# A change to a kernel

A Trainium2 kernel in Tile. Each change is traced through the code before it is run; then its result is given, and at the end why.

## The reference

~~~python
import math
import jax, jax.numpy as jnp
from jax import lax
import numpy as np
D_MODEL = 1024
BATCH = 1
SEQ = 2048
DEPTH = 1
GLA_HEADS = 4
GLA_DK = 64
GLA_DV = 128
GLA_QK_WIDTH = GLA_HEADS * GLA_DK
GLA_WIDTH = GLA_HEADS * GLA_DV
GATE_RANK = 16
GATE_NORMALIZER = 16.0
CHUNK = 64
CONV_WIDTH = D_MODEL // 2
CONV_GROUPS = 8
CONV_K = 3
MIX_WIDTH = GLA_WIDTH + CONV_WIDTH
D_FF = int(math.ceil(8 * D_MODEL / 3 / 256) * 256)
NORM_EPS = 1e-6
COL_Q = GLA_QK_WIDTH
COL_K = GLA_QK_WIDTH
COL_V = GLA_WIDTH
COL_G = GLA_WIDTH
COL_A = GATE_RANK
COL_CB = CONV_WIDTH
COL_CC = CONV_WIDTH
COL_CH = CONV_WIDTH
IN_COLS = COL_Q + COL_K + COL_V + COL_G + COL_A + COL_CB + COL_CC + COL_CH
kernel_name = "hymba_gla_shortconv_block"
def rmsnorm(x, g):
    xf = x.astype(jnp.float32)
    y = xf * lax.rsqrt(jnp.mean(xf * xf, axis=-1, keepdims=True) + NORM_EPS)
    return (y * g.astype(jnp.float32)).astype(x.dtype)
def gla_chunked(q, k, v, log_a):
    bsz, seq, heads, dk = q.shape
    dv = v.shape[-1]
    n_chunks = seq // CHUNK
    def to_chunks(t):
        return t.astype(jnp.float32).reshape(bsz, n_chunks, CHUNK, heads, t.shape[-1]).transpose(1, 0, 3, 2, 4)
    q, k, v, log_a = to_chunks(q), to_chunks(k), to_chunks(v), to_chunks(log_a)
    b = jnp.cumsum(log_a, axis=-2)
    b_last = b[..., -1:, :]
    q_i = q * jnp.exp(b)
    k_i = k * jnp.exp(-b)
    k_s = k * jnp.exp(b_last - b)
    causal = jnp.tril(jnp.ones((CHUNK, CHUNK), dtype=bool))
    scores = jnp.einsum('nbhck,nbhsk->nbhcs', q_i, k_i)
    scores = jnp.where(causal, scores, 0.0)
    o_intra = jnp.einsum('nbhcs,nbhsv->nbhcv', scores, v)
    chunk_kv = jnp.einsum('nbhsk,nbhsv->nbhkv', k_s, v)
    chunk_decay = jnp.exp(b_last[..., 0, :])
    def step(state, inp):
        dec, kv_c = inp
        return dec[..., None] * state + kv_c, state
    state0 = jnp.zeros((bsz, heads, dk, dv), jnp.float32)
    _, state_prev = lax.scan(step, state0, (chunk_decay, chunk_kv))
    o_inter = jnp.einsum('nbhck,nbhkv->nbhcv', q_i, state_prev)
    o = o_intra + o_inter
    return o.transpose(1, 0, 3, 2, 4).reshape(bsz, seq, heads, dv)
def causal_depthwise_conv(u, w):
    seq = u.shape[1]
    u_pad = jnp.pad(u, ((0, 0), (CONV_K - 1, 0), (0, 0)))
    y = w[0] * u_pad[:, 0:seq]
    for j in range(1, CONV_K):
        y = y + w[j] * u_pad[:, j:j + seq]
    return y
def setup_inputs(seed: int = 0) -> dict:
    key = jax.random.key(seed)
    ks = jax.random.split(key, 16)
    f32 = jnp.float32
    n = lambda k, shape, scale: (jax.random.normal(k, shape, f32) * scale)
    return {
        "x": n(ks[0], (BATCH, SEQ, D_MODEL), 1.0),
        "norm1_g": 1.0 + n(ks[1], (DEPTH, D_MODEL), 0.02),
        "w_in": n(ks[2], (DEPTH, D_MODEL, IN_COLS), D_MODEL ** -0.5),
        "w_gate_up": n(ks[3], (DEPTH, GATE_RANK, GLA_QK_WIDTH), GATE_RANK ** -0.5),
        "b_gate": n(ks[4], (DEPTH, GLA_QK_WIDTH), 0.01),
        "gla_norm_g": 1.0 + n(ks[5], (DEPTH, GLA_DV), 0.02),
        "conv_w": n(ks[6], (DEPTH, CONV_K, CONV_WIDTH), CONV_K ** -0.5),
        "w_out": n(ks[7], (DEPTH, MIX_WIDTH, D_MODEL), MIX_WIDTH ** -0.5),
        "norm2_g": 1.0 + n(ks[8], (DEPTH, D_MODEL), 0.02),
        "w_ffn_gate": n(ks[9], (DEPTH, D_MODEL, D_FF), D_MODEL ** -0.5),
        "w_ffn_up": n(ks[10], (DEPTH, D_MODEL, D_FF), D_MODEL ** -0.5),
        "w_ffn_down": n(ks[11], (DEPTH, D_FF, D_MODEL), D_FF ** -0.5),
        "norm_f_g": 1.0 + n(ks[12], (D_MODEL,), 0.02),
    }
def reference(x, norm1_g, w_in, w_gate_up, b_gate, gla_norm_g, conv_w, w_out,
              norm2_g, w_ffn_gate, w_ffn_up, w_ffn_down, norm_f_g):
    bsz, seq, _ = x.shape
    splits = np.cumsum([COL_Q, COL_K, COL_V, COL_G, COL_A, COL_CB, COL_CC])
    for l in range(DEPTH):
        h = rmsnorm(x, norm1_g[l])
        proj = h @ w_in[l]
        p_q, p_k, p_v, p_g, p_a, c_b, c_c, c_h = jnp.split(proj, splits, axis=-1)
        q = p_q.reshape(bsz, seq, GLA_HEADS, GLA_DK) * (GLA_DK ** -0.5)
        k = p_k.reshape(bsz, seq, GLA_HEADS, GLA_DK)
        v = p_v.reshape(bsz, seq, GLA_HEADS, GLA_DV)
        gate_logits = (p_a @ w_gate_up[l] + b_gate[l]).astype(jnp.float32)
        log_a = (jax.nn.log_sigmoid(gate_logits) / GATE_NORMALIZER).reshape(bsz, seq, GLA_HEADS, GLA_DK)
        o = gla_chunked(q, k, v, log_a)
        o = rmsnorm(o, gla_norm_g[l]).astype(x.dtype)
        o = o * jax.nn.silu(p_g.reshape(bsz, seq, GLA_HEADS, GLA_DV))
        o_gla = o.reshape(bsz, seq, GLA_WIDTH)
        u = c_c * c_h
        o_conv = c_b * causal_depthwise_conv(u, conv_w[l])
        mixed = jnp.concatenate([o_gla, o_conv], axis=-1) @ w_out[l]
        x = x + mixed
        h2 = rmsnorm(x, norm2_g[l])
        ffn = (jax.nn.silu(h2 @ w_ffn_gate[l]) * (h2 @ w_ffn_up[l])) @ w_ffn_down[l]
        x = x + ffn
    return rmsnorm(x, norm_f_g)
_drawn_inputs = setup_inputs
def setup_inputs(seed=0):
    import zlib
    import numpy as np
    out = dict(_drawn_inputs(seed))
    spreads = {}
    factors = {'b_gate': 8.0, 'gla_norm_g': 6.834, 'norm2_g': 4.98, 'norm_f_g': 2.887}
    for name, (base, spread) in spreads.items():
        noise = np.random.default_rng([zlib.crc32(name.encode()), seed]).standard_normal(out[name].shape)
        drawn = base * np.exp(spread * noise) if base else spread * noise
        out[name] = __import__('jax').numpy.asarray(drawn.astype(out[name].dtype))
    for name, factor in factors.items():
        out[name] = (out[name] * factor).astype(out[name].dtype)
    return out
~~~

## The kernel

This version passes the check below.

~~~python
from itertools import chain
import concourse.bass as bass
import concourse.tile as tile
from concourse import mybir
from concourse._compat import with_exitstack
from concourse.masks import make_identity
F32 = mybir.dt.float32
F32R = mybir.dt.float32r
U32 = mybir.dt.uint32
AF = mybir.ActivationFunctionType
ALU = mybir.AluOpType
PSUM = bass.MemoryType.PSUM
DRAM = bass.MemoryType.DRAM
P = 128
D = 1024
SEQ = 2048
PB = 512
NB = SEQ // PB
KD = D // P
PT = PB // P
HEADS = 4
DFF = 2816
NF = DFF // P
EPS = 1e-6
PRODUCTS = [
    ("A11", "B11"), ("S1", "T1"), ("A12", "B21"), ("S2", "T2"),
    ("S3", "T3"), ("A22", "T4"), ("S4", "B22"),
]
C_G1, C_G2, C_GF, C_BG, C_GN, C_CW = 0, 8, 16, 24, 26, 27
N_SMALL = 39
@with_exitstack
def tile_hymba_block(ctx, tc, x, xt, win, wa, wgu, wout, wffn, wdown, small, out):
    nc = tc.nc
    act, dve, pool, pe = nc.scalar, nc.vector, nc.gpsimd, nc.tensor
    def pool_of(name, bufs, **kw):
        return ctx.enter_context(tc.tile_pool(name=name, bufs=bufs, **kw))
    const = pool_of("const", 1)
    opp = pool_of("opp", 28)
    rawp = pool_of("rawp", 2)
    wqp = pool_of("wqp", 4)
    tp = pool_of("tp", 9)
    bx = pool_of("bx", 11)
    tiny = pool_of("tiny", 2)
    ps = pool_of("ps", 8, space=PSUM)
    dram = pool_of("dram", 1, space=DRAM)
    ident = const.tile([P, P], F32, name="ident")
    make_identity(nc, ident)
    ones = const.tile([P, P], F32, name="ones")
    dve.memset(ones[:], 1.0)
    mask = const.tile([P, 2, P], F32, name="mask")
    dve.memset(mask[:], 1.0)
    pool.affine_select(
        out=mask[:], in_=mask[:], compare_op=ALU.is_ge, fill=0.0, base=0,
        pattern=[[0, 2], [1, P]], channel_multiplier=-1,
    )
    one_t = ones[:, 0:1]
    sml = const.tile([P, N_SMALL], F32, name="sml")
    nc.sync.dma_start(sml[:], small)
    wgu_sb = const.tile([P, 256], F32, name="wgu_sb")
    wa_sb = const.tile([P, KD, 32], F32, name="wa_sb")
    scores = const.tile([P, HEADS, P], F32, name="scores")
    dve.memset(scores[:], 0.0)
    carry = const.tile([P, HEADS, P], F32, name="carry")
    dve.memset(carry[:], 0.0)
    state = [const.tile([P, P], F32, name=f"state{i}") for i in range(2)]
    halo = const.tile([P, 4, 2], F32, name="halo")
    dve.memset(halo[:], 0.0)
    def scratch(name, n):
        return [
            [dram.tile([P, PB], F32, name=f"{name}{b}_{i}") for i in range(n)] for b in range(NB)
        ]
    s_kq, s_d, s_v, s_g = scratch("sk", 4), scratch("sd", 2), scratch("sv", 4), scratch("sg", 4)
    s_mix, s_x1, s_act = scratch("sm", 4), scratch("sx", KD), scratch("sa", NF)
    s_gla = [dram.tile([P, HEADS, PB], F32, name=f"sgla{b}") for b in range(NB)]
    s_rb = [dram.tile([P, PB], F32, name=f"srb{b}") for b in range(NB)]
    def col(c):
        return sml[:, c : c + 1]
    def bank(name="mm"):
        return ps.tile([P, PB], F32, name=name, tag="mm")
    def tt(name):
        return tp.tile([P, PB], F32, name=name, tag="t")
    def bt(name, shape=(P, PB)):
        return bx.tile(list(shape), F32, name=name, tag="b")
    def load(dst, src):
        nc.sync.dma_start(dst, src)
    def store(dst, src):
        nc.scalar.dma_start(dst, src)
    def split(src, hi, lo):
        act.activation(hi, src, AF.Copy)
        dve.tensor_tensor(lo, src, hi.bitcast(F32), ALU.subtract)
    def rsqrt(y, v, l, y0):
        act.activation(l, v, AF.Ln)
        act.activation(y0, l, AF.Exp, scale=-0.5)
        dve.tensor_tensor(l, y0, y0, ALU.mult)
        dve.scalar_tensor_tensor(l, l, -0.5, v, ALU.mult, ALU.mult)
        dve.scalar_tensor_tensor(y, l, 1.5, y0, ALU.add, ALU.mult)
    def column_rstd(ssq, n):
        tot = bank("tot")
        pe.matmul(tot[:], ones[:], ssq[:], start=True, stop=True)
        finish_rstd(ssq, tot, n)
        return ssq
    def finish_rstd(v, tot, n):
        l, y0 = bt("l"), bt("y0")
        dve.tensor_scalar(v[:], tot[:], 1.0 / n, EPS, ALU.mult, ALU.add)
        rsqrt(v[:], v[:], l[:], y0[:])
    background = []
    pace = [0]
    def step():
        while background:
            try:
                next(background[0])
                return
            except StopIteration:
                background.pop(0)
    def tick():
        pace[0] += 1
        if pace[0] % 2 == 0:
            step()
    def drain_background(until=lambda: False):
        while background and not until():
            step()
    def split_op(src):
        o = opp.tile([P, 2, PB], F32R, name="op", tag="op")
        split(src, o[:, 0, :], o[:, 1, :])
        return o
    def build(quad):
        ops = {b: [] for _, b in PRODUCTS}
        def put(n, src):
            ops[n].append(split_op(src[:]))
        for k in range(4):
            b11 = quad(k, 0)
            put("B11", b11)
            b12 = quad(k, 1)
            t1 = bt("t1")
            pool.tensor_tensor(t1[:], b12[:], b11[:], ALU.subtract)
            put("T1", t1)
            b21 = quad(k + 4, 0)
            put("B21", b21)
            b22 = quad(k + 4, 1)
            pool.tensor_tensor(t1[:], b22[:], t1[:], ALU.subtract)
            put("T2", t1)
            pool.tensor_tensor(b12[:], b22[:], b12[:], ALU.subtract)
            put("T3", b12)
            pool.tensor_tensor(t1[:], t1[:], b21[:], ALU.subtract)
            put("T4", t1)
            put("B22", b22)
        return ops
    def build_first(quad, w):
        ops = {b: [] for _, b in PRODUCTS}
        h, o = {}, {}
        quarters = ("A11", "A12"), ("A21", "A22")
        for j in range(2):
            for r in range(2):
                o[r, j] = bank()
            for k in range(KD):
                h[k, j] = quad(k, j)
                x = split_op(h[k, j][:])
                name = ("B11", "B12")[j] if k < 4 else ("B21", "B22")[j]
                ops.setdefault(name, []).append(x)
                c = slice(k % 4 * P, (k % 4 + 1) * P)
                for r in range(2):
                    q = w[quarters[r][k // 4]]
                    pe.matmul(o[r, j][:], q[:, 0, c], x[:, 0, :], start=k == 0, stop=False)
                    pe.matmul(o[r, j][:], q[:, 0, c], x[:, 1, :], start=False, stop=False)
                    pe.matmul(o[r, j][:], q[:, 1, c], x[:, 0, :], start=False, stop=k == KD - 1)
        for k in range(4):
            t1 = bt("t1")
            b11, b12, b21, b22 = h[k, 0], h[k, 1], h[k + 4, 0], h[k + 4, 1]
            for n, y, a, b in (
                ("T1", t1, b12, b11), ("T2", t1, b22, t1), ("T3", b12, b22, b12), ("T4", t1, t1, b21)
            ):
                pool.tensor_tensor(y[:], a[:], b[:], ALU.subtract)
                ops[n].append(split_op(y[:]))
        return ops, [(r, j, o[r, j], True) for j in range(2) for r in range(2)]
    def weight_quarter(src):
        h = wqp.tile([P, 2, PB], F32R, name="wq", tag="wq")
        split(src, h[:, 0, :], h[:, 1, :])
        return h
    def raw_weights(src):
        raw = rawp.tile([P, 4, PB], F32, name="raw", tag="raw")
        load(raw[:], src)
        return raw
    def unit_weights(src):
        raw = raw_weights(src)
        a11, a12, a22, a21 = [raw[:, i, :] for i in range(4)]
        s1 = rawp.tile([P, PB], F32, name="s1", tag="s1", bufs=1)[:]
        w = {"A11": weight_quarter(a11)}
        pool.tensor_tensor(s1, a21, a22, ALU.add)
        w["S1"] = weight_quarter(s1)
        w["A12"] = weight_quarter(a12)
        pool.tensor_tensor(a21, a11, a21, ALU.subtract)
        pool.tensor_tensor(a11, s1, a11, ALU.subtract)
        w["S2"] = weight_quarter(a11)
        w["S3"] = weight_quarter(a21)
        w["A22"] = weight_quarter(a22)
        pool.tensor_tensor(a12, a12, a11, ALU.subtract)
        w["S4"] = weight_quarter(a12)
        return w
    def product_step(o, w, op, k, first):
        c = slice(k * P, (k + 1) * P)
        wh, wl = w[:, 0, c], w[:, 1, c]
        xh, xl = op[k][:, 0, :], op[k][:, 1, :]
        pe.matmul(o[:], wh, xh, start=first and k == 0, stop=False, skip_group_check=True)
        pe.matmul(o[:], wh, xl, start=False, stop=False, skip_group_check=True)
        pe.matmul(o[:], wl, xh, start=False, stop=k == 3, skip_group_check=True)
    def unit(src, ops, wide=()):
        w = unit_weights(src)
        o = [None] * 7
        def mul(i, bank_of=None):
            if i in wide:
                return
            o[i] = bank() if bank_of is None else o[bank_of]
            n, m = PRODUCTS[i]
            for k in range(4):
                product_step(o[i], w[n], ops[m], k, bank_of is None)
            tick()
        for i in wide:
            o[i] = bank()
        for k in range(4 if wide else 0):
            for i in wide:
                n, m = PRODUCTS[i]
                product_step(o[i], w[n], ops[m], k, True)
            step()
        mul(0)
        p1 = tt("p1")
        act.activation(p1[:], o[0][:], AF.Copy)
        mul(1)
        if wide:
            mul(2)
            c11 = tt("c11")
            dve.tensor_tensor(c11[:], o[2][:], p1[:], ALU.add)
        else:
            mul(2, 0)
            c11 = o[0]
        mul(3)
        u2 = tt("u2")
        dve.tensor_tensor(u2[:], o[3][:], p1[:], ALU.add)
        if wide:
            mul(4)
            dve.tensor_tensor(p1[:], u2[:], o[4][:], ALU.add)
        else:
            mul(4, 3)
            dve.tensor_tensor(p1[:], o[3][:], p1[:], ALU.add)
        c22 = tt("c22")
        dve.tensor_tensor(c22[:], o[1][:], p1[:], ALU.add)
        mul(5)
        dve.tensor_tensor(p1[:], p1[:], o[5][:], ALU.subtract)
        if wide:
            dve.tensor_tensor(u2[:], u2[:], o[1][:], ALU.add)
            mul(6)
        else:
            mul(6, 1)
        dve.tensor_tensor(u2[:], u2[:], o[6 if wide else 1][:], ALU.add)
        return [(0, 0, c11, not wide), (1, 1, c22, False), (1, 0, p1, False), (0, 1, u2, False)]
    def settled(c, in_psum):
        if not in_psum:
            return c
        s = tt("c11")
        act.activation(s[:], c[:], AF.Copy)
        return s
    def silu(c, in_psum):
        s = tt("sg") if in_psum else c
        act.activation(s[:], c[:], AF.Silu)
        return s
    rbs = {}
    def row_stats(b):
        ssq = tiny.tile([P, PT, 2], F32, name="ssq", tag="ssq")
        for t in range(PT):
            for e in range(2):
                xn = bt("xn")
                r0 = b * PB + t * P
                load(xn[:], x[r0 : r0 + P, e * PB : (e + 1) * PB])
                act.activation(xn[:], xn[:], AF.Square, accum_out=ssq[:, t, e : e + 1])
            yield
        v, l, y0 = [tiny.tile([P, PT], F32, name=n, tag=n) for n in ("msq", "rl", "ry")]
        dve.tensor_tensor(v[:], ssq[:, :, 0], ssq[:, :, 1], ALU.add)
        dve.tensor_scalar(v[:], v[:], 1.0 / D, EPS, ALU.mult, ALU.add)
        rsqrt(v[:], v[:], l[:], y0[:])
        rb_ps = bank("rb_ps")
        for t in range(PT):
            rep = tiny.tile([P, P], F32, name="rep", tag="rep")
            dve.tensor_copy(rep[:], v[:, t : t + 1].to_broadcast([P, P]))
            pe.transpose(rb_ps[:, t * P : (t + 1) * P], rep[:], ident[:])
        rb = bt("rb2")
        act.activation(rb[:], rb_ps[:], AF.Copy)
        store(s_rb[b][:], rb[:])
    raws = {}
    first_weights = {}
    def first_stats():
        for j in range(2):
            rb = tiny.tile([P, PB], F32, name="rb2", tag="rb")
            for k in range(KD):
                h = bt("h") if j else tt("h")
                load(h[:], xt[j, :, k, :])
                raws[j, k] = h
                if k == 0:
                    act.activation(rb[:], h[:], AF.Square)
                else:
                    q = opp.tile([P, 2, PB], F32, name="q", tag="op")
                    act.activation(q[:, 0, :], h[:], AF.Square)
                    dve.tensor_tensor(rb[:], rb[:], q[:, 0, :], ALU.add)
            if j == 0:
                raw = raw_weights(win[0])
            rbs[j] = column_rstd(rb, D)
            if j == 0:
                for n, i in (("A11", 0), ("A21", 3), ("A12", 1), ("A22", 2)):
                    first_weights[n] = weight_quarter(raw[:, i, :])
    def scaled(src, g, rb, h=None):
        if h is None:
            h = bt("h")
            load(h[:], src)
        dve.scalar_tensor_tensor(h[:], h[:], g, rb[:], ALU.mult, ALU.mult)
        return h
    def build_h(half):
        a = [bank("a_ps") for _ in range(2)]
        for j in range(2):
            b = 2 * half + j
            if b not in rbs:
                rbs[b] = tiny.tile([P, PB], F32, name="rb2", tag="rb")
                load(rbs[b][:], s_rb[b][:])
        def quad(k, j):
            h = scaled(
                xt[2 * half + j, :, k, :], col(C_G1 + k), rbs[2 * half + j],
                raws.get((2 * half + j, k)),
            )
            p0 = 32 * (k % 4)
            pe.matmul(
                a[j][p0 : p0 + 32, :], wa_sb[:, k, :], h[:], start=k < 4, stop=k >= 4,
                tile_position=(0, p0), skip_group_check=True,
            )
            return h
        first = None
        if half == 0:
            ops, first = build_first(quad, first_weights)
        else:
            ops = build(quad)
        a_sb = [bt("a_sb") for _ in range(2)]
        for j in range(2):
            act.activation(a_sb[j][:], a[j][:], AF.Copy)
            background.append(forget_gate(2 * half + j, a_sb[j]))
        return ops, first
    def forget_gate(b, a_sb):
        em, dn, el = [
            tiny.tile([P, 2, PT], F32, name=n, tag=n, bufs=4) for n in ("em", "dn", "el")
        ]
        for i in range(2):
            z = bank("z")
            pe.matmul(z[:], wgu_sb[:, i * P : (i + 1) * P], a_sb[:], start=True, stop=True)
            bg = col(C_BG + i)
            t1, t2 = bt("g1"), bt("g2")
            act.activation(t1[:], z[:], AF.Abs, bias=bg)
            dve.tensor_scalar(t2[:], z[:], bg, 0.0, ALU.add, ALU.min)
            act.activation(t1[:], t1[:], AF.Exp, scale=-1.0)
            act.activation(t1[:], t1[:], AF.Ln, bias=one_t)
            dve.tensor_tensor(t2[:], t2[:], t1[:], ALU.subtract)
            for t in range(PT):
                s = slice(t * P, (t + 1) * P)
                dve.tensor_tensor_scan(t1[:, s], ones[:], t2[:, s], 0.0, ALU.mult, ALU.add)
            bs = t1.rearrange("p (a b) -> p a b", b=P)
            dd = t2.rearrange("p (a b) -> p a b", b=P)
            act.activation(em[:, i, :], bs[:, :, 63], AF.Exp, scale=1.0 / 16.0)
            dve.tensor_tensor(dd, bs, bs[:, :, 63:64].to_broadcast([P, PT, P]), ALU.subtract)
            act.activation(el[:, i, :], dd[:, :, P - 1], AF.Exp, scale=1.0 / 16.0)
            dve.tensor_tensor(dn[:, i, :], em[:, i, :], el[:, i, :], ALU.mult)
            store(s_d[b][i][:], t2[:])
            yield
        decays[b] = em, dn, el
    def in_proj(half, ops, first):
        def units():
            for u in range(12):
                yield first if u == 0 and first else unit(win[u], ops)
        units = units()
        for dst, i0 in ((s_kq, 0), (s_kq, 2), (s_v, 0), (s_v, 2)):
            for r, j, c, p in next(units):
                store(dst[2 * half + j][i0 + r][:], settled(c, p)[:])
        for i0 in (0, 2):
            for r, j, c, p in next(units):
                store(s_g[2 * half + j][i0 + r][:], silu(c, p)[:])
        background.append(gla_half(half))
        for i0 in (0, 2):
            cc = {(r, j): settled(c, p) for r, j, c, p in next(units)}
            ch = {(r, j): c for r, j, c, _ in next(units)}
            for r in range(2):
                i = i0 + r
                for j in range(2):
                    s = tp.tile([P, PB + 2], F32, name="u", tag="t")
                    dve.tensor_tensor(s[:, 2:], ch[r, j][:], cc[r, j][:], ALU.mult)
                    dve.tensor_copy(s[:, 0:2], halo[:, i, :])
                    dve.tensor_copy(halo[:, i, :], s[:, PB : PB + 2])
                    y = cc[r, j]
                    dve.tensor_scalar(y[:], s[:, 0:PB], col(C_CW + i), None, ALU.mult)
                    for n in (1, 2):
                        dve.scalar_tensor_tensor(
                            y[:], s[:, n : n + PB], col(C_CW + 4 * n + i), y[:], ALU.mult, ALU.add
                        )
            for r, j, c, _ in next(units):
                y = cc[r, j]
                dve.tensor_tensor(y[:], c[:], y[:], ALU.mult)
                store(s_mix[2 * half + j][i0 + r][:], y[:])
    def gla_half(half):
        chunks = [(b, t) for b in (2 * half, 2 * half + 1) for t in range(PT)]
        nxt = gla_load(*chunks[0])
        for n, (b, t) in enumerate(chunks):
            cur = nxt
            s = gla_scores(b, t, *cur)
            yield
            if n + 1 < len(chunks):
                nxt = gla_load(*chunks[n + 1])
            o = gla_outputs(b, t, *s)
            yield
            gla_finish(b, t, *o)
            done.add((b, t))
            yield
    decays = {}
    done = set()
    def gla_load(b, t):
        s = slice(t * P, (t + 1) * P)
        kq, e, vt, g = [bt(n, (P, 4, P)) for n in ("kq", "ee", "vt", "gt")]
        for dst, src in ((kq, s_kq[b]), (e[:, 2:4, :], s_d[b]), (vt, s_v[b]), (g, s_g[b])):
            for i, r in enumerate(src):
                load(dst[:, i, :], r[:, s])
        act.activation(e[:, 0:2, :], e[:, 2:4, :], AF.Exp, scale=-1.0 / 16.0)
        act.activation(e[:, 2:4, :], e[:, 2:4, :], AF.Exp, scale=1.0 / 16.0)
        dve.tensor_tensor(kq[:, 0:2, :], kq[:, 0:2, :], e[:, 0:2, :], ALU.mult)
        dve.scalar_tensor_tensor(
            kq[:, 2:4, :], kq[:, 2:4, :], 0.125, e[:, 2:4, :], ALU.mult, ALU.mult
        )
        return kq, e, vt, g
    def gla_scores(b, t, kq, kt, v, g):
        sc = [ps.tile([P, 2, P], F32, name="sc", tag="mm") for _ in range(2)]
        for i in range(2):
            for e in range(2):
                r = slice(64 * e, 64 * e + 64)
                pe.matmul(sc[e][:, i, :], kq[r, i, :], kq[r, 2 + i, :], start=True, stop=True)
        smv = scores.rearrange("p (i e) c -> p e i c", e=2)
        for e in range(2):
            dve.copy_predicated(smv[:, e], mask[:].bitcast(U32), sc[e][:])
        kt_ps = ps.tile([P, 2, P], F32, name="kt_ps", tag="mm")
        for i in range(2):
            pe.transpose(kt_ps[:, i, :], kq[:, i, :], ident[:])
        v_ps = ps.tile([P, HEADS, P], F32, name="v_ps", tag="mm")
        for h in range(HEADS):
            pe.transpose(v_ps[:, h, :], v[:, h, :], ident[:])
        act.activation(kt[:, 0:2, :], kt_ps[:], AF.Copy)
        act.activation(v[:], v_ps[:], AF.Copy)
        if b or t:
            em = decays[b][0]
            for h in range(HEADS):
                i, r = h // 2, slice(64 * (h % 2), 64 * (h % 2) + 64)
                act.activation(carry[r, h, :], state[i][r, :], AF.Copy, scale=em[r, i, t : t + 1])
        return kq, kt, v, g
    def gla_outputs(b, t, kq, kt, v, g):
        first = b == 0 and t == 0
        _, dn, el = decays[b]
        o = ps.tile([P, HEADS, P], F32, name="o_ps", tag="mm")
        for h in range(HEADS):
            pe.matmul(o[:, h, :], v[:, h, :], scores[:, h, :], start=True, stop=first)
            if not first:
                pe.matmul(o[:, h, :], carry[:, h, :], kq[:, 2 + h // 2, :], start=False, stop=True)
        if b < NB - 1 or t < PT - 1:
            kv = ps.tile([P, 2, P], F32, name="kv", tag="mm")
            for i in range(2):
                for e in range(2):
                    pe.matmul(
                        kv[64 * e : 64 * e + 64, i, :], kt[:, i, 64 * e : 64 * e + 64],
                        v[:, 2 * i + e, :], start=True, stop=True,
                    )
            for i in range(2):
                last = el[:, i, t : t + 1]
                if first:
                    dve.tensor_scalar(state[i][:], kv[:, i, :], last, None, ALU.mult)
                else:
                    kvs = tiny.tile([P, P], F32, name="kvs", tag="kvs")
                    dve.tensor_scalar(kvs[:], kv[:, i, :], last, None, ALU.mult)
                    dve.scalar_tensor_tensor(
                        state[i][:], state[i][:], dn[:, i, t : t + 1], kvs[:], ALU.mult, ALU.add
                    )
        o2 = o.rearrange("p h c -> p (h c)")
        osb, sq = bt("osb"), bt("sq")
        act.activation(osb[:], o2, AF.Copy)
        act.activation(sq[:], o2, AF.Square)
        return osb, sq, g
    def gla_finish(b, t, osb, sq, g):
        rs = column_rstd(sq, P)
        dve.scalar_tensor_tensor(osb[:], osb[:], col(C_GN), rs[:], ALU.mult, ALU.mult)
        ov = osb.rearrange("p (h c) -> p h c", c=P)
        dve.tensor_tensor(ov, ov, g[:], ALU.mult)
        store(s_gla[b][:, :, t * P : (t + 1) * P], ov)
    def plain_weights(src, n):
        raw = rawp.tile([P, 4, PB], F32, name="raw", tag="raw")
        load(raw[:, 0:n, :], src)
        for i in range(n):
            h = weight_quarter(raw[:, i, :])
            for k in range(4):
                yield h[:, 0, k * P : (k + 1) * P], h[:, 1, k * P : (k + 1) * P]
    def sum_squares(ssq, y, first):
        if first:
            act.activation(ssq[:], y[:], AF.Square)
        else:
            q = tt("q")
            act.activation(q[:], y[:], AF.Square)
            pool.tensor_tensor(ssq[:], ssq[:], q[:], ALU.add)
    def build_mix(half):
        ops = []
        for k in range(KD):
            pair = []
            for j in range(2):
                b = 2 * half + j
                m = bt("m")
                load(m[:], s_gla[b][:, k, :] if k < HEADS else s_mix[b][k - HEADS][:])
                pair.append(split_op(m[:]))
            ops.append(pair)
        return ops
    def rb_later(ssq, b):
        yield
        rb = column_rstd(ssq, D)
        store(s_rb[b][:], rb[:])
        yield
    def out_proj(half, ops):
        ssq = [tiny.tile([P, PB], F32, name=f"ssx{j}", tag=f"ssx{j}", bufs=1) for j in range(2)]
        ws = chain.from_iterable(plain_weights(wout[u], 4) for u in range(4))
        for d0 in range(0, KD, 2):
            o = {(e, j): bank() for e in range(2) for j in range(2)}
            for k in range(KD):
                for e in range(2):
                    wh, wl = next(ws)
                    for j in range(2):
                        m = ops[k][j]
                        pe.matmul(o[e, j][:], wh, m[:, 0, :], start=k == 0, stop=False)
                        pe.matmul(o[e, j][:], wh, m[:, 1, :], start=False, stop=False)
                    for j in range(2):
                        pe.matmul(
                            o[e, j][:], wl, ops[k][j][:, 0, :], start=False, stop=k == KD - 1
                        )
                tick()
            for e in range(2):
                for j in range(2):
                    b, dt = 2 * half + j, d0 + e
                    y = tt("y")
                    load(y[:], xt[b, :, dt, :])
                    dve.tensor_tensor(y[:], y[:], o[e, j][:], ALU.add)
                    store(s_x1[b][dt][:], y[:])
                    sum_squares(ssq[j], y, dt == 0)
        for j in range(2):
            background.append(rb_later(ssq[j], 2 * half + j))
    def build_h2(half):
        rb = []
        for j in range(2):
            r = tiny.tile([P, PB], F32, name="rb2", tag="rb")
            load(r[:], s_rb[2 * half + j][:])
            rb.append(r)
        return build(lambda k, j: scaled(s_x1[2 * half + j][k][:], col(C_G2 + k), rb[j]))
    def ffn_up(half, ops):
        for m in range(NF // 2):
            us = unit(wffn[2 * m], ops, range(7) if m == 0 else ())
            sg = {(r, j): silu(c, p) for r, j, c, p in us}
            for r, j, c, _ in unit(wffn[2 * m + 1], ops):
                s = sg[r, j]
                dve.tensor_tensor(s[:], c[:], s[:], ALU.mult)
                store(s_act[2 * half + j][2 * m + r][:], s[:])
    def build_act(b):
        ops = []
        for f in range(NF):
            a = bt("av")
            load(a[:], s_act[b][f][:])
            ops.append(split_op(a[:]))
        return ops
    def ffn_down(b, ops):
        ssq = tiny.tile([P, PB], F32, name="ssx0", tag="ssx0", bufs=1)
        ws = chain.from_iterable(plain_weights(wdown[u], 4) for u in range(11))
        ys = []
        for d0 in range(0, KD, 4):
            o = [bank() for _ in range(4)]
            for f in range(NF):
                for e in range(4):
                    wh, wl = next(ws)
                    pe.matmul(o[e][:], wh, ops[f][:, 0, :], start=f == 0, stop=False)
                    pe.matmul(o[e][:], wh, ops[f][:, 1, :], start=False, stop=False)
                    pe.matmul(o[e][:], wl, ops[f][:, 0, :], start=False, stop=f == NF - 1)
                tick()
            for e in range(4):
                y = tt("y")
                load(y[:], s_x1[b][d0 + e][:])
                dve.tensor_tensor(y[:], y[:], o[e][:], ALU.add)
                sum_squares(ssq, y, d0 + e == 0)
                ys.append(y)
        def finish():
            yield
            rb = column_rstd(ssq, D)
            for dt in range(KD):
                y = ys[dt]
                dve.scalar_tensor_tensor(y[:], y[:], col(C_GF + dt), rb[:], ALU.mult, ALU.mult)
                store(out[b, :, dt, :], y[:])
                if dt % 2:
                    yield
        background.append(finish())
    act.preload_act_table_set("natural_log_exp_and_others")
    first_stats()
    load(wa_sb[:], wa)
    load(wgu_sb[:], wgu)
    for half in range(2):
        ops, first = build_h(half)
        if half == 0:
            background.extend([row_stats(2), row_stats(3)])
        in_proj(half, ops, first)
    for half in range(2):
        drain_background(lambda: (2 * half + 1, PT - 1) in done)
        out_proj(half, build_mix(half))
    for half in range(2):
        ffn_up(half, build_h2(half))
        for j in range(2):
            ffn_down(2 * half + j, build_act(2 * half + j))
    drain_background()
_INS = ["x", "xt", "win", "wa", "wgu", "wout", "wffn", "wdown", "small"]
_OUTS = [((NB, P, KD, PB), "float32")]
def _layout(i):
    import numpy as np
    c = np.ascontiguousarray
    x = np.asarray(i["x"])[0]
    w = np.asarray(i["w_in"])[0]
    q, k, v, g, a = 0, 256, 512, 1024, 1536
    cb, cc, ch = 1552, 2064, 2576
    def tiles(m, c0):
        return m[:, c0 : c0 + P].reshape(-1, P, P)
    def unit(m, c0, c1):
        t0, t1 = tiles(m, c0), tiles(m, c1)
        quads = [t0[:4], t0[4:], t1[4:], t1[:4]]
        return np.stack(quads).transpose(2, 0, 1, 3).reshape(P, 4, PB)
    win = [unit(w, s, s + P) for s in (k, q, v, v + 256, g, g + 256)]
    for i0 in (0, 256):
        win += [unit(w, s + i0, s + i0 + P) for s in (cc, ch, cb)]
    wa = np.zeros((P, KD, 32), w.dtype)
    wa[:, :, :16] = w[:, a : a + 16].reshape(KD, P, 16).transpose(1, 0, 2)
    wgu = np.zeros((4, 32, 256), w.dtype)
    wgu[:, :16] = np.asarray(i["w_gate_up"])[0]
    wg, wu = np.asarray(i["w_ffn_gate"])[0], np.asarray(i["w_ffn_up"])[0]
    ff = []
    for m in range(NF // 2):
        ff += [unit(s, 2 * m * P, (2 * m + 1) * P) for s in (wg, wu)]
    def stream(m, n, group):
        t = np.stack([tiles(m, d * P) for d in range(KD)])
        t = t.reshape(KD // group, group, -1, P, P).transpose(0, 2, 1, 3, 4).reshape(n, 16, P, P)
        return t.transpose(0, 2, 1, 3).reshape(n, P, 4, PB)
    small = np.concatenate(
        [
            np.asarray(i["norm1_g"])[0].reshape(8, P),
            np.asarray(i["norm2_g"])[0].reshape(8, P),
            np.asarray(i["norm_f_g"]).reshape(8, P),
            np.asarray(i["b_gate"])[0].reshape(2, P),
            np.asarray(i["gla_norm_g"])[0].reshape(1, P),
            np.asarray(i["conv_w"])[0].reshape(12, P),
        ]
    ).T
    return {
        "x": c(x),
        "xt": c(x.reshape(NB, PB, KD, P).transpose(0, 3, 2, 1)),
        "win": c(np.stack(win)),
        "wa": wa,
        "wgu": wgu.reshape(P, 256),
        "wout": c(stream(np.asarray(i["w_out"])[0], 4, 2)),
        "wffn": c(np.stack(ff)),
        "wdown": c(stream(np.asarray(i["w_ffn_down"])[0], 11, 4)),
        "small": c(small),
    }
def kernel(**inputs):
    import numpy as _np
    import concourse.bacc as _bacc
    import concourse.tile as _tile
    from concourse import mybir as _mybir
    from concourse.bass_utils import run_bass_kernel_spmd as _run
    nc = _bacc.Bacc("TRN2", target_bir_lowering=False, num_devices=1)
    given = _layout(inputs)
    arrays, args = {}, []
    for name in _INS:
        a = given[name]
        arrays[f"in_{name}_dram"] = a
        args.append(
            nc.dram_tensor(
                f"in_{name}_dram", a.shape, _mybir.dt.from_np(a.dtype), kind="ExternalInput"
            ).ap()
        )
    for i, (shape, dtype) in enumerate(_OUTS):
        dt = _mybir.dt.from_np(_np.dtype(dtype))
        args.append(nc.dram_tensor(f"out_{i}_dram", shape, dt, kind="ExternalOutput").ap())
    with _tile.TileContext(nc, schedule_with_timeline_sim=True) as tc:
        tile_hymba_block(tc, *args)
    r = _run(nc, [arrays], core_ids=[0])
    o = r.results[0]["out_0_dram"]
    return o.transpose(0, 3, 2, 1).reshape(1, SEQ, D)
~~~

## The check

Each version is built for the chip and then run in the instruction-level simulator with its race detector on. The run must end, and the outputs must be finite and agree with the reference within bounds. A version can fail by a data race, a semaphore race, a deadlock, NaN or inf, wrong values, a read of memory that it has not written, or a refusal by the build. The simulator fills memory that was never written with NaN and refuses most reads of bytes that still belong to an earlier tile. Tile gives a tile its slot at its first write; tiles of one tag take their slots in the order in which the code first writes them, while other ready work may be reordered; a deadlock over slots is found when the kernel is built. The race detector takes semaphore waits and drains, with what follows from them, as order. Queue order serves between TensorE's matmuls and transposes, except in the row-tile case below; on another engine it does not order a compute instruction's write after an earlier compute instruction's read, whatever the distance. It also counts as data races, when nothing orders them, two engines on one PSUM bank and 32-partition quadrant, reads included; two matmuls from different row tiles of one tiling mode into one bank and quadrant; and two Pool instructions in which different Q7 cores both read or both write the same 16 partitions, the cores being counted from each operand's start partition. A wait on an engine's compute instruction covers its earlier compute instructions. Most reads of SBUF or PSUM bytes last written under another tensor's name are refused, padding included.

## Change 1, to the kernel above

~~~diff
--- before.py
+++ after.py
@@ -1,3 +1,4 @@
+from contextlib import ExitStack
 from itertools import chain
 import concourse.bass as bass
 import concourse.tile as tile
@@ -82,12 +83,12 @@
     def bt(name, shape=(P, PB)):
         return bx.tile(list(shape), F32, name=name, tag="b")
     def load(dst, src):
-        nc.sync.dma_start(dst, src)
+        return nc.sync.dma_start(dst, src)
     def store(dst, src):
         nc.scalar.dma_start(dst, src)
     def split(src, hi, lo):
         act.activation(hi, src, AF.Copy)
-        dve.tensor_tensor(lo, src, hi.bitcast(F32), ALU.subtract)
+        return dve.tensor_tensor(lo, src, hi.bitcast(F32), ALU.subtract)
     def rsqrt(y, v, l, y0):
         act.activation(l, v, AF.Ln)
         act.activation(y0, l, AF.Exp, scale=-0.5)
@@ -149,12 +150,21 @@
         ops = {b: [] for _, b in PRODUCTS}
         h, o = {}, {}
         quarters = ("A11", "A12"), ("A21", "A22")
+        tot = bank("tot")
+        last = None
         for j in range(2):
             for r in range(2):
                 o[r, j] = bank()
             for k in range(KD):
-                h[k, j] = quad(k, j)
-                x = split_op(h[k, j][:])
+                with ExitStack() as stack:
+                    if last is not None:
+                        stack.enter_context(tc.issue_after(last.ins))
+                    h[k, j] = quad(k, j)
+                x = opp.tile([P, 2, PB], F32R, name="op", tag="op")
+                last = split(h[k, j][:], x[:, 0, :], x[:, 1, :])
+                if j == 0 and k < 4:
+                    second_stats(tot, 2 * k)
+                    second_stats(tot, 2 * k + 1)
                 name = ("B11", "B12")[j] if k < 4 else ("B21", "B22")[j]
                 ops.setdefault(name, []).append(x)
                 c = slice(k % 4 * P, (k % 4 + 1) * P)
@@ -284,27 +294,33 @@
         rb = bt("rb2")
         act.activation(rb[:], rb_ps[:], AF.Copy)
         store(s_rb[b][:], rb[:])
-    raws = {}
-    first_weights = {}
+    raws, first_weights, last_load = {}, {}, []
     def first_stats():
         for j in range(2):
-            rb = tiny.tile([P, PB], F32, name="rb2", tag="rb")
             for k in range(KD):
                 h = bt("h") if j else tt("h")
-                load(h[:], xt[j, :, k, :])
                 raws[j, k] = h
-                if k == 0:
-                    act.activation(rb[:], h[:], AF.Square)
-                else:
-                    q = opp.tile([P, 2, PB], F32, name="q", tag="op")
-                    act.activation(q[:, 0, :], h[:], AF.Square)
-                    dve.tensor_tensor(rb[:], rb[:], q[:, 0, :], ALU.add)
+                last_load[:] = [load(h[:], xt[j, :, k, :])]
             if j == 0:
                 raw = raw_weights(win[0])
-            rbs[j] = column_rstd(rb, D)
-            if j == 0:
-                for n, i in (("A11", 0), ("A21", 3), ("A12", 1), ("A22", 2)):
-                    first_weights[n] = weight_quarter(raw[:, i, :])
+        rb = tiny.tile([P, PB], F32, name="rb2", tag="rb")
+        for k in range(KD):
+            if k == 0:
+                act.activation(rb[:], raws[0, k][:], AF.Square)
+            else:
+                q = opp.tile([P, 2, PB], F32, name="q", tag="op")
+                act.activation(q[:, 0, :], raws[0, k][:], AF.Square)
+                dve.tensor_tensor(rb[:], rb[:], q[:, 0, :], ALU.add)
+        rbs[0] = column_rstd(rb, D)
+        for n, i in (("A11", 0), ("A21", 3), ("A12", 1), ("A22", 2)):
+            first_weights[n] = weight_quarter(raw[:, i, :])
+    def second_stats(tot, k):
+        q = opp.tile([P, 2, PB], F32, name="q", tag="op")
+        act.activation(q[:, 0, :], raws[1, k][:], AF.Square)
+        pe.matmul(tot[:], ones[:], q[:, 0, :], start=k == 0, stop=k == KD - 1)
+        if k == KD - 1:
+            rbs[1] = tiny.tile([P, PB], F32, name="rb2", tag="rb")
+            finish_rstd(rbs[1], tot, D)
     def scaled(src, g, rb, h=None):
         if h is None:
             h = bt("h")
@@ -368,7 +384,10 @@
     def in_proj(half, ops, first):
         def units():
             for u in range(12):
-                yield first if u == 0 and first else unit(win[u], ops)
+                with ExitStack() as stack:
+                    if half == 0 and u == 1:
+                        stack.enter_context(tc.issue_after(last_load[0].ins))
+                    yield first if u == 0 and first else unit(win[u], ops)
         units = units()
         for dst, i0 in ((s_kq, 0), (s_kq, 2), (s_v, 0), (s_v, 2)):
             for r, j, c, p in next(units):
~~~

### Trace

1. Hunks in order.
 - Import of `ExitStack`: no buffer.
 - `load` and `split` now return their instruction (the SP DMA, and the DVE subtract).
 - `build_first`: a PSUM bank `tot` (tag mm); `split_op` opened out into `opp.tile` plus `split`; `quad` wrapped in `issue_after(last.ins)`; for j=0, k<4, two calls of `second_stats`.
 - `first_stats`: the x loads of both blocks come first, block 0's statistics follow, and block 1's are gone. `second_stats` is new: it makes `q` (tag op), matmuls into `tot`, and at k=7 creates `rbs[1]` (tag rb) and calls `finish_rstd`.
 - `in_proj`: the unit u=1 of half 0 is traced under `issue_after(last_load[0].ins)`.

2. `split` in the loop. Its new arguments are `h[k, j][:], x[:, 0, :], x[:, 1, :]`, matching `split(src, hi, lo)`. The tile is still F32R [P, 2, PB], and `split_op` made the same one. ACT writes hi and DVE writes lo, both in SBUF, so the operands stay legal. `last` is a DVE instruction.

3. Can the edge from `last` form a cycle? On trip j=0, k=0, `last` is None. On k=1 the edge goes to the DVE work in `quad(1, 0)`, which is the `scalar_tensor_tensor` of `scaled`; it points backward to the split of k=0. The split of k=0 needs h[0,0] and one op slot, and nothing from k=1. On trip j=1, k=7 it is the same against k=6. Every edge follows program order, so there is no loop through it. The matmul inside `quad` is on PE and takes no edge.

4. PSUM slots. Tag mm has 8 banks. `first_stats` uses one in `column_rstd`, free once the `tensor_scalar` has read it. Then the first writes are a[0] (quad k=0), `tot` (second_stats 0), o[0,0], o[1,0], and at j=1 a[1], o[0,1], o[1,1]. The live peak is 2 + 1 + 4 = 7, and `tot` ends at j=0, k=3. This fits in 8.

5. Op slots. Tag op has 28. Block 0's seven q tiles free after their adds. In the loop each of k=0..3 takes one op and two q; the q frees after its matmul. The ops kept are 16 from the loop and 16 - 4 = 12... that last figure needs a recount: T1 to T4 have four each, 16, giving 32. `PRODUCTS` needs B11, T1, B21, T2, T3, T4, B22, 7 × 4 = 28; the B12 operands (4) are read only by the direct matmuls of the loop, so their slots free before the T tiles need them. 12 + 16 = 28 fits, and the q tiles are long released.

6. Does the accumulation over `tot` hold? `second_stats(tot, 2 * k)` and `2 * k + 1` for k=0,1,2,3 give 0..7, so `start` is true at 0 and `stop` at 7. The `raws[1, k]` are squared before j=1's `scaled` overwrites them in place, and that order is carried by Tile's write-after-read tracking. The o matmuls between go to other banks. The sum over features of squares equals ones times the sum of q, as before, in another order. `finish_rstd(rbs[1], tot, D)` then writes the new tile; `l` and `y0` make 8 + 2 = 10 of 11 tag-b slots.

7. Moved reads: who writes `rbs[1]` before its first reader? `quad(k, 1)` looks up `rbs[2 * half + j]` only at call time, for j=1, after k=3 of j=0, where it exists. But there is an earlier user of the key. `build_h` is unchanged and runs before `build_first`: `if b not in rbs:` then `rbs[b] = tiny.tile(...)` and `load(rbs[b][:], s_rb[b][:])`. In the old code `first_stats` set both `rbs[0]` and `rbs[1]`, so half 0 skipped the branch.

8. Run it for half 0. After the new `first_stats`, `rbs` holds key 0 only. j=0: b=0, present. j=1: b=1, absent, so a [128, 512] tile is made and loaded from `s_rb[1]`. Who has written `s_rb[1]`? `row_stats` stores `s_rb[b]` only for 2 and 3 (`[row_stats(2), row_stats(3)]`), and after this point. `rb_later` stores `s_rb[1]` only from `out_proj(0)`, after both in_proj halves. So in program order no write precedes this read. The load reads never-written DRAM.

9. Is the loaded value used? `second_stats` replaces the dictionary entry by a fresh tile at k=7, so quad with j=1 uses the right scale and the loaded tile has no reader. The numbers of the output are not touched by it. The DMA itself still reads bytes that nothing wrote, whether or not its result is dead, and the check counts that. Could Tile reorder the load behind the later store? The dependency is write-after-read, which keeps the store after the load. Nothing closes this one.

10. Slots of tag rb (2): block 0's rb, the dead tile, the new `rbs[1]`. The dead one has only its load as an accessor, so its slot frees for the third. No deadlock arises from it.

11. `in_proj` edge: during u=1 the context stays open across the `yield`, covering SP loads traced there, `win[1]` and background loads. All come after `last_load` (xt[1], k=7) in program order, and that load waits for nothing later. This closes.

12. Weighing: the only fault found is the load of `s_rb[1]` in `build_h(0)`, certain on every schedule, and met early at the build or at the DMA. It reads unwritten memory; being reported as NaN on the way is a less likely label, as is a refusal by the builder. The forecast is a failure by reading memory never written.

Verdict before the run: it reads memory that it has not written, or goes out of bounds (chance of passing: 5 in 100).

### Result

The version produced NaN or inf.

~~~text
NonfiniteError: srb1_300 has 65536 nan elements, 100%
~~~

## Trying a fix

Step 8 found this fault: the 65536 NaN elements of `srb1_300` are the whole 128 × 512 tile `s_rb[1]`, loaded when `if b not in rbs:` meets b=1 without key 1. The repair must confine that load to half 1, whose statistics `row_stats` stores.

~~~diff
--- before.py
+++ after.py
@@ -332,5 +332,5 @@
         for j in range(2):
             b = 2 * half + j
-            if b not in rbs:
+            if half:
                 rbs[b] = tiny.tile([P, PB], F32, name="rb2", tag="rb")
                 load(rbs[b][:], s_rb[b][:])
~~~

Half 0 now loads no statistics: key 0 comes from `first_stats`, and key 1 is set on trip j=0, k=3, before `quad` first looks it up with j=1. Half 1 loads keys 2 and 3 as before. No tile or bank is added, and tag rb loses one dead tile. The remaining risk is a fault hidden by the first one, in the `issue_after` edges or the new order of slots; the recounted bounds of 7 banks and 28 op slots make that small. Chance of passing: 90 in 100.

The patched version passed the check.

The run confirms that half 0 needs no stored statistics and that the rest of the change stands with it (the patched version was not run on a chip). The patch cures the fault: the stray read is gone, with no order added and no overlap or hunk given up. The forecast's "7 banks" is wrong: `finish_rstd` reads `tot` before a[1], o[0,1] and o[1,1] are first written, so the peak is 6.

## Why change 1 failed

The rule comes from the stated check: the simulator fills memory that was never written with NaN, and a load of it is reported even when nothing uses the result. Before the change, `first_stats` set both keys ahead of `build_h`, so the test `if b not in rbs:` kept half 0 away from the scratch.

By the code a chip would be unharmed: `second_stats` replaces `rbs[1]` before any j=1 `scaled` looks it up. Only the checker objects (not run on a chip).

The trace in hindsight. The real cause was found. Steps 7 and 8 decided it.

Step 12 ranked the report wrongly: "reported as NaN on the way is a less likely label". The report was of nan elements in that very buffer.

Step 4 is false in "The live peak is 2 + 1 + 4 = 7". The tiles a[1], o[0,1] and o[1,1] need `rbs[1]`, which `finish_rstd` makes from `tot`, so they come after the bank's last read; the peak is 2 + 4 = 6.

Step 11 is false in "and background loads". The seven calls of `tick` in that unit take three steps of the background. These run only `forget_gate`, which loads nothing, so the edge goes to the load of `win[1]` alone. The step's conclusion stands.

The result settles that a load whose value nobody uses is still reported. The patched version, otherwise the same, also bears out that the slots of step 5 suffice and that the edges of steps 3 and 11 close no cycle. It has no dead tile, so it does not test step 10; there the failing version itself was built and reached the simulator, so its three tiles of tag rb gave no deadlock over slots. No step rested on left-out lines.

To carry over. When a change delays filling a cache-like dictionary, find every `not in` test on it that now runs earlier than the fill, and check who has written what its fallback loads, even if the loaded value is later discarded.
